# A change to a kernel

A Trainium2 kernel in raw Bass. Each change is traced through the code before it is run; then its result is given, and at the end why.

## The inputs

From the reference program:

~~~python
D_MODEL = 1024
BATCH = 1
SEQ = 512
DEPTH = 1
D_MIX = D_MODEL
ATTN_WIDTH = D_MIX // 2
SSM_WIDTH = D_MIX - ATTN_WIDTH
QK_NOPE_DIM = 128
QK_ROPE_DIM = 64
V_HEAD_DIM = 128
N_ATTN_HEADS = ATTN_WIDTH // V_HEAD_DIM
Q_RANK = D_MODEL // 4
KV_RANK = D_MODEL // 8
ROPE_THETA = 10000.0
Q_BLOCK = 128
SSM_GROUP_CH = 16
SSM_GROUPS = SSM_WIDTH // SSM_GROUP_CH
SSM_STATE = 64
DT_MIN = 1e-3
DT_MAX = 1e-1
EPS = 1e-6
SPLITS = (Q_RANK, KV_RANK, QK_ROPE_DIM, ATTN_WIDTH, SSM_WIDTH, SSM_WIDTH)
D_IN = sum(SPLITS)
DEPTH_2 = 2
HEAD_DIM = 64
N_NSA_HEADS = 8
N_NSA_KV = 2
NSA_GROUP = N_NSA_HEADS // N_NSA_KV
N_FOX_HEADS = 8
MIX_WIDTH = (N_NSA_HEADS + N_FOX_HEADS) * HEAD_DIM
N_BRANCH = 3
CMP_LEN = 32
CMP_STRIDE = 16
CMP_HIDDEN = 256
SEL_BLOCK = 64
SEL_TOPK = 16
WINDOW = 512
SEL_Q_BLOCK = 32
ROPE_THETA_2 = 500000.0
ROPE_DIMS = HEAD_DIM // 4
D_FF = 4 * D_MODEL
NORM_EPS = 1e-6
NEG_INF = -1e30
FORCED_SCORE = 1e4
NSA_Q_COLS = N_NSA_HEADS * HEAD_DIM
def setup_inputs(seed=0):
    out = dict(first_inputs(seed))
    for name, value in second_inputs(seed + 1).items():
        if name != "x":
            out[name + "_2"] = value
    return out
def setup_inputs(seed=0):
    import zlib
    import numpy as np
    out = dict(_drawn_inputs(seed))
    spreads = {}
    factors = {'s5_lam_re': 200.0,
     'b_glu': 8.0,
     'b_nsa_gate_2': 36.326,
     'cmp_pos_k_2': 8.0,
     'cmp_b1_k_2': 64.0,
     'cmp_b2_k_2': 200.0,
     'cmp_b1_v_2': 8.0,
     'cmp_b2_v_2': 6.528,
     's5_lam_im': 24.896,
     's5_log_dt': 26.168,
     's5_b_re': 34.376,
     's5_b_im': 34.432,
     's5_c_re': 34.008,
     's5_c_im': 34.472}
    for name, (base, spread) in spreads.items():
        noise = np.random.default_rng([zlib.crc32(name.encode()), seed]).standard_normal(out[name].shape)
        drawn = base * np.exp(spread * noise) if base else spread * noise
        out[name] = __import__('jax').numpy.asarray(drawn.astype(out[name].dtype))
    for name, factor in factors.items():
        out[name] = (out[name] * factor).astype(out[name].dtype)
    return out
~~~

## The kernel

This version passes the check below. Parts that the changes do not touch are left out, as marked.

~~~python
from contextlib import ExitStack
from collections import namedtuple
import numpy as np
import concourse.bass as bass
from concourse import mybir
F32 = mybir.dt.float32
F32R = mybir.dt.float32r
I32 = mybir.dt.int32
ALU = mybir.AluOpType
ACT = mybir.ActivationFunctionType
AX_X = mybir.AxisListType.X
P = 128
SEQ = 512
D = 1024
T = SEQ // P
KD = D // P
# ... lines 17 to 19 left out
WIDE = 512
G, CH, ST = 32, 16, 64
L = 8
NC = SEQ // L
NQ, GQ = 4, 8
SCALE1 = float(NOPE + ROPE1) ** -0.5
DEPTH = 2
HD = 64
# ... lines 28 to 62 left out
def constants():
# ... lines 64 to 71 left out
    c2, s2 = rope_table_2()
# ... lines 73 to 106 left out
DG = 2 * G
DQ = 2 * GQ
NK = L + 1
def one_units(a, unit, colblock, quad, t_blocks, sem):
# ... lines 111 to 113 left out
    quad("gs", [((0, 512), t_blocks(w, (c_gs, c_gs + 512)))], sem.gs_ps, T)
    quad("za", [((0, 448), t_blocks(w, (c_q, 448)))], sem.za_ps, T)
    quad("ga", [((0, 512), t_blocks(w, (c_ga, c_ga + 512)))], sem.ga_ps, T)
# ... lines 117 to 126 left out
def build(nc, a, out, first=True, second=True):
# ... lines 128 to 140 left out
    with ExitStack() as ctx:
        sem = namedtuple("Semaphores", names)(*[ctx.enter_context(nc.semaphore("s_" + n)) for n in names])
# ... lines 143 to 146 left out
        psum = ctx.enter_context(nc.psum_tensor("ps", [P, 8, 512], F32))
        ps = [psum[:, b, :] for b in range(8)]
# ... lines 149 to 153 left out
        ident, swap2 = sb("ident", P), sb("swap2", P)
# ... lines 155 to 172 left out
        BIG = sb("BIG", BIGW)
# ... lines 174 to 328 left out
        def split_lo(eng, l, j):
            u, hi, lo, whole = parts_of(l, j)
            eng.wait_ge(sem.w_hi, NSPLIT * l + j + 1)
            if j == 4 or l and j == 0:
                eng.wait_ge(sem.w_lo, NSPLIT * l + j)
# ... lines 334 to 385 left out
        def norm_evacuate(dve, v, t, low):
            g0 = R_NORM + 8 * (v - 1)
            for half in range(2):
# ... lines 389 to 391 left out
                nc.vector.tensor_tensor(
                    low[0][:, 4 * half:4 * half + 4, P * t:P * t + P],
                    ps[norm_bank(v, t, half)][:].rearrange("p (k n) -> p k n", k=4),
                    gain[:, :, None].to_broadcast([P, 4, P]), ALU.mult).then_inc(sem.x_gained, 1)
# ... lines 396 to 427 left out
        def post_factor(pool, w, t):
# ... lines 429 to 432 left out
            pool_link(nc.gpsimd.tensor_scalar(pms[:, t:t + 1], pms[:, t:t + 1], 1.0 / D, EPS, ALU.mult, ALU.add))
# ... lines 434 to 442 left out
        def post_add(dve, w, t):
            dve.wait_ge(sem.post_rstd, T * w + t + 1)
            dve.wait_ge(sem.post_y, 8 * w + order_of(w).index((t, 1)) + 1)
            nc.vector.scalar_tensor_tensor(X[:, t, :], Y[:, t, :], prstd[:, t:t + 1], X[:, t, :],
                                           ALU.mult, ALU.add).then_inc(sem.x_new, 1)
# ... lines 448 to 513 left out
        def dve_link(ins, eng=nc.vector):
            chains["dve"] += 1
            ins.then_inc(sem.dve_chain, 1)
            eng.wait_ge(sem.dve_chain, chains["dve"])
        def pool_link(ins, eng=nc.gpsimd):
            chains["pool"] += 1
            ins.then_inc(sem.pool_chain, 1)
            eng.wait_ge(sem.pool_chain, chains["pool"])
        def act_link(ins, eng=nc.scalar):
            chains["act"] += 1
            ins.then_inc(sem.act_chain, 1)
            eng.wait_ge(sem.act_chain, chains["act"])
        if first:
            GA, GS = carve(0, T, WIDE), carve(2048, T, WIDE)
            ZT = carve(4096, 4, SEQ)
            YP = carve(6144, T, WIDE)
            ZN = postg[:].rearrange("p (a n) -> p a n", a=2)
            UT = carve(9216, G, NC)
            W1 = carve(11264, DQ, P)
            M3 = carve(13312, DQ, NK * CH)
            U8 = BIG[0:NC, 11264:11264 + G * P].rearrange("p (g n) -> p g n", g=G)
            M1 = carve(15616, DQ, L * CH)
            KT = BIG[0:CH, 11264:11264 + GQ * 240].rearrange("p (g n) -> p g n", g=GQ)
            TMP = BIG[:, 17664:17664 + 1152]
            TT = carve(18816, GQ, P)
            CC, SS_ = carve(19840, DQ, NC), carve(20864, DQ, NC)
            SA, SV = carve(21888, DQ, NC), carve(22912, DQ, NC)
            B1_, B2_ = carve(23936, DQ, CH), carve(24192, DQ, CH)
            BB, BW = carve(24448, DQ, CH), carve(24704, DQ, CH)
            C1_, C2_ = carve(24960, 2, P), carve(25216, 2, P)
            CN = carve(25472, 4, P)
            AR, AI = carve(25984, NK, DG), carve(26560, NK, DG)
            WP = BIG[:, 27136:27136 + 2 * 6 * DG].rearrange("p (a n g) -> p a n g", a=2, n=6)
            YS = BIG[:, 8192:8192 + 512]
            TMP_P = BIG[:, 8704:8704 + 512]
# ... lines 549 to 554 left out
            DK = BIG[0:CH, 28400:28528].rearrange("p (g n) -> p g n", g=GQ)
# ... lines 556 to 571 left out
            swap1, turn = sb("swap1", P), sb("turn", P)
            ass, ams, ars = sb("ass", 2, T), sb("ams", T), sb("ars", 2, T)
        def one_params_dma(act):
# ... lines 575 to 578 left out
            act.dma_start(LDT, a["s5_log_dt"].rearrange("a d g -> a (d g)").to_broadcast([P, DG])).then_inc(sem.par_in, 16)
            for dst, n in ((col, "c_col"), (swap1, "c_swap1"), (turn, "c_turn")):
                act.dma_start(dst[:], a[n]).then_inc(sem.par_in, 16)
            act.dma_start(DROW, a["s5_d"][0].rearrange("(g h) -> g h", h=CH)).then_inc(sem.par_in, 16)
        def one_bc_dma(act, q):
            if q:
                act.wait_ge(sem.b_bar, q)
                act.wait_ge(sem.cT_ps, q)
            gs_ = slice(GQ * q, GQ * q + GQ)
            for d in range(2):
                re, im = (a[n][0, d, gs_].rearrange("g p h -> p g h") for n in ("s5_b_re", "s5_b_im"))
                for dst, parts in ((B1_, (re, im)), (B2_, (im, re))):
                    for o in range(2):
                        act.dma_start(dst[ST * o:ST * o + ST, GQ * d:GQ * d + GQ, :], parts[o]).then_inc(sem.bc_in, 16)
# ... lines 593 to 597 left out
        def one_pe(pe):
# ... lines 599 to 602 left out
            for i in range(2):
                nc.tensor.transpose(ps[6][:, DG * i:DG * i + DG], LAM[:, i, :], ident[0:DG, 0:DG])
            nc.tensor.transpose(ps[6][0:CH, P:P + G], DROW, ident[0:G, 0:G]).then_inc(sem.par_ps, 1)
            def natural(name, bank, m, width, done, k_from=0, k_to=KD):
                wv = block_of(name, pe, 512)
                for k in range(k_from, k_to):
                    last = nc.tensor.matmul(ps[bank][:, 0:width], HT[:, k, P * m:P * m + P], wv[:, k, 0:width],
# ... lines 610 to 630 stand in the diff
            turn_rows(pe)
            pe.wait_ge(sem.u_sb, T)
            for b in range(4):
                for g in range(8):
                    last = nc.tensor.transpose(ps[b][:, NC * g:NC * g + NC], U8[:, 8 * b + g, :], ident[0:NC, 0:NC])
                last.then_inc(sem.uT_ps, 1)
# ... lines 637 to 700 stand in the diff
            mix_pe(pe)
        def s5_pe_c(pe, q):
            pe.wait_ge(sem.bc_in, N_BC * (q + 1))
            if q:
                pe.wait_ge(sem.y_sb, q)
# ... lines 706 to 741 stand in the diff
                pe.wait_ge(sem.cT, q + 1)
                pe.wait_ge(sem.b_bar, q + 1)
                if q:
                    pe.wait_ge(sem.yp, 2 * q)
                    pe.wait_ge(sem.y_sb, q)
            else:
                pe.wait_ge(sem.tap_sb, 2 * q + 1)
            for j in range(4):
                g = 4 * b + j
                lo = ps[4][0:CH, P * j:P * j + P]
                nc.tensor.matmul(lo, BB[:, GQ + g, :], M3[:, GQ + g, CH:NK * CH], start=True, stop=True)
                nc.tensor.matmul(lo[:, P - CH:P], BB[:, g, :], M3[:, g, 0:CH], start=False, stop=True,
                                 skip_group_check=True)
                last = nc.tensor.matmul(ps[5][0:CH, 112 * j:112 * j + 112], BB[:, g, :], M3[:, g, CH:L * CH],
                                        start=True, stop=True)
            last.then_inc(sem.tap_ps, 1)
        def s5_pe_outputs(pe, q):
            pe.wait_ge(sem.toep, 128 * (q + 1))
            pe.wait_ge(sem.state, 3 * q + 3)
            for g in range(GQ):
                y = ps[5][:, NC * g:NC * g + NC]
                nc.tensor.matmul(y, TT[:, g, :], UT[:, GQ * q + g, :], start=True, stop=True)
                nc.tensor.matmul(y[:, 1:NC], M3[:, g, CH:NK * CH], SV[:, g, 0:NC - 1], start=False, stop=True,
                                 skip_group_check=True)
                last = nc.tensor.matmul(y[:, 0:NC - 1], M3[:, GQ + g, 0:L * CH], SV[:, GQ + g, 0:NC - 1][:, ::-1],
                                        start=False, stop=True, skip_group_check=True)
            last.then_inc(sem.y_ps, 1)
        def s5_pe_turn(pe, q):
            pe.wait_ge(sem.y_sb, q + 1)
            for b in range(2):
                for j in range(4):
                    g = 4 * b + j
                    last = nc.tensor.transpose(ps[4 - 2 * b][0:NC, P * j:P * j + P], YS[:, NC * g:NC * g + NC], ident[:])
                last.then_inc(sem.yT_ps, 1)
        def glu_pe(pe):
            pe.wait_ge(sem.ge, 1)
            for m in range(T):
                pe.wait_ge(sem.v1, m + 1)
                for k in range(4):
                    last = nc.tensor.transpose(ps[m][:, P * k:P * k + P], YG[:, m, P * k:P * k + P], ident[:])
# ... lines 782 to 791 left out
        def latent_pe(pe):
            wq = arrived(pe, "uq")
            pe.wait_ge(sem.turned, 4 * NQ)
            for h in range(H1):
                if h == 2:
                    pe.wait_ge(sem.yp, 2 * NQ)
# ... lines 798 to 810 left out
            for r in range(3):
                b = 6 + r % 2
                if r == 0:
                    pe.wait_ge(sem.ga, T)
# ... lines 815 to 825 left out
        def attention_pe(pe):
# ... lines 827 to 832 left out
            for u in range(NU1 + 4):
                if u < NU1:
# ... lines 835 to 837 left out
                    tok = slice(P * m, P * m + P)
# ... lines 839 to 843 left out
                if 0 <= w < NU1:
# ... lines 845 to 849 left out
                    for b in range(T):
                        last = nc.tensor.transpose(ps[3 + w % 2][:, P * b:P * b + P], PR1[:, w % 2, P * b:P * b + P], ident[:])
# ... lines 852 to 862 left out
        def mix_pe(pe):
            for i in range(8):
# ... lines 865 to 873 left out
                for k in range(4):
                    last = nc.tensor.transpose(ps[i][:, P * k:P * k + P], src[:, P * k:P * k + P], ident[:])
                last.then_inc(sem.m1ix_ps, 1)
            pe.wait_ge(sem.m1ix, 8)
            for e, (t, half) in enumerate(MIX_ORDER):
                wv = block_of(f"wo{half}", pe, 512)
                for k in range(KD):
                    last = nc.tensor.matmul(ps[in_bank(t, half)][:], HT[:, k, P * t:P * t + P], wv[:, k, :],
                                            start=(k == 0), stop=(k == KD - 1))
# ... lines 883 to 887 left out
        TT2 = nc.vector.tensor_tensor
        TS = nc.vector.tensor_scalar
        def reduce_angle(x, t1, t2):
            dve_link(TS(t1, x, 1.0 / TWO_PI, ROUND, ALU.mult, ALU.add))
            dve_link(TS(t1, t1, ROUND, None, ALU.subtract))
            for part in (PI2_A, PI2_B, PI2_C):
                dve_link(nc.vector.scalar_tensor_tensor(x, t1, -part, x, ALU.mult, ALU.add))
            dve_link(TS(t1, x, PI_SAFE, -PI_SAFE, ALU.min, ALU.max))
            dve_link(TS(t2, t1, -1.0, None, ALU.mult))
            dve_link(TT2(t2, t2, t1, ALU.max))
            return TS(t2, t2, -1.0, float(np.float32(np.pi / 2)), ALU.mult, ALU.add)
        def cmul(out_c, out_s, ac, as_, bc, bs, t1, t2):
            TT2(t1, as_, bs, ALU.mult)
            TT2(t2, as_, bc, ALU.mult)
# ... lines 902 to 904 left out
            dve_link(TT2(out_s, out_s, t2, ALU.add))
        def one_params(dve):
# ... lines 907 to 917 left out
            dve.wait_ge(sem.amp, NK)
# ... lines 919 to 925 left out
            dve_link(TT2(CRE, CRE, T2, ALU.add))
# ... lines 927 to 929 left out
            dve_link(TT2(DEN, DEN, T1, ALU.add))
# ... lines 931 to 939 left out
            while n < L:
                b = lambda v: v[:, n:n + 1, :].to_broadcast([P, n, DG])
                t1, t2 = TMP[:, 0:n * DG].rearrange("p (n g) -> p n g", g=DG), TMP[:, 512:512 + n * DG].rearrange("p (n g) -> p n g", g=DG)
                cmul(UC[:, n + 1:2 * n + 1, :], US[:, n + 1:2 * n + 1, :], UC[:, 1:n + 1, :], US[:, 1:n + 1, :], b(UC), b(US), t1, t2)
                n *= 2
            TT2(AR, UC, EA, ALU.mult)
            dve_link(TT2(AI, US, EA, ALU.mult))
            nc.vector.tensor_copy(DECAY, EA[:, L, :])
            nc.vector.tensor_copy(WP[:, 0, 0, :], UC[:, L, :])
            dve_link(nc.vector.tensor_copy(WP[:, 1, 0, :], US[:, L, :]))
            for n in range(5):
                c, s = WP[:, 0, n, :], WP[:, 1, n, :]
                cmul(WP[:, 0, n + 1, :], WP[:, 1, n + 1, :], c, s, c, s, TMP[:, 0:DG], TMP[:, DG:2 * DG])
            nc.vector.tensor_copy(T1, T1).then_inc(sem.par, 1)
# ... lines 954 to 977 stand in the diff
            TT2(four(BB), pg(CRE, CH), four(B1_), ALU.mult)
            TT2(t, pg(CIM, CH), four(B2_), ALU.mult)
            TT2(four(BW), pg(CRE, CH), four(B2_), ALU.mult)
            dve_link(TT2(t2, pg(CIM, CH), four(B1_), ALU.mult))
            TT2(four(BB), four(BB), t, ALU.add)
            dve_link(TT2(four(BW), four(BW), t2, ALU.subtract))
            TS(BW.rearrange("p g n -> p (g n)"), BW.rearrange("p g n -> p (g n)"), col[:, 2:3], None, ALU.mult)\
                .then_inc(sem.b_bar, 1)
# ... lines 986 to 1039 stand in the diff
                dve.wait_ge(sem.st_sb, 2 * q + d + 1)
                TT2(flat(SV, d), flat(CC, d), flat(SA, d), ALU.mult)
                dve.wait_ge(sem.turn_ps, 4 * q + d + 1)
                dve_link(TT2(ps[2 + d][:], ps[2 + d][:], flat(SS_, d), ALU.mult))
                TT2(flat(SV, d), flat(SV, d), ps[2 + d][:], ALU.add).then_inc(sem.turned, 1)
                dve.wait_ge(sem.turned, 4 * q + d + 1)
            def scans(d):
                for g in range(GQ):
                    dg = G * d + GQ * q + g
                    last = nc.vector.tensor_tensor_scan(SA[:, GQ * d + g, :], DECAY[:, dg:dg + 1].to_broadcast([P, NC]),
                                                        SV[:, GQ * d + g, :], 0.0, ALU.mult, ALU.add)
                last.then_inc(sem.state, 1)
            turn_back(0)
# ... lines 1053 to 1062 stand in the diff
                TT2(flat(SV, d), flat(CC, d), flat(SA, d), ALU.mult)
                dve_link(TT2(ps[2 + d][:], ps[2 + d][:], flat(SS_, d), ALU.mult))
                TT2(flat(SV, d), flat(SV, d), ps[2 + d][:], ALU.subtract).then_inc(sem.turned, 1)
                dve.wait_ge(sem.turned, 4 * q + d + 3)
            nc.vector.tensor_copy(DK[:, 0, 0:1], DK[:, 0, 0:1]).then_inc(sem.state, 1)
        def s5_outputs(act, q):
            for b in range(2):
                act.wait_ge(sem.yT_ps, 2 * q + b + 1)
                src = ps[4 - 2 * b][0:NC, :].rearrange("p (g m i n) -> p i m g n", g=4, m=T, i=2)
                for i in range(2):
                    c = CH * (GQ * q + 4 * b)
                    dst = YP[NC * i:NC * i + NC, :, c:c + 4 * CH].rearrange("p m (g n) -> p m g n", g=4)
                    last = nc.scalar.activation(dst, src[:, i, :, :, :], ACT.Copy)
                last.then_inc(sem.yp, 1)
        def one_dve(dve):
            norm_scale(dve, 0, 0)
            norm_scale(dve, 0, 1)
            for t in range(T):
                norm_evacuate_one(nc.vector, dve, t, 0)
# ... lines 1082 to 1094 stand in the diff
            dve_link(nc.vector.tensor_copy(ANG[:, 1, :].rearrange("p (i c) -> p i c", i=L), POS.rearrange("p (c i) -> p i c", i=L)))
            dve_link(TS(ang, ANG[:, 1, :], col[:, 0:1], None, ALU.mult))
            reduce_angle(ang, ROT[:, 0, :], ROT[:, 1, :]).then_inc(sem.angle, 1)
# ... lines 1098 to 1100 left out
            for r in range(3):
# ... lines 1102 to 1106 left out
                TT2(raw, ROT[:, r % 2, :], ps[b][:], ALU.add).then_inc(sem.rope_done, 1)
# ... lines 1108 to 1110 left out
            for m in range(T):
# ... lines 1112 to 1114 left out
                TT2(GTMP[:, m % 2, :], ps[4 + m][:], BGLU, ALU.add).then_inc(sem.glu_x, 1)
# ... lines 1116 to 1146 left out
            for m in range(T):
                dve.wait_ge(sem.mixer_rstd, T + m + 1)
                nc.vector.scalar_tensor_tensor(O1[:, m, :], O1[:, m, :], ars[:, 1, m:m + 1], GA[:, m, :], ALU.mult, ALU.mult)\
# ... lines 1150 to 1153 left out
        def mix1_copy(dve, i, m, row, k0):
            dve.wait_ge(sem.m1ix_ps, i + 1)
            dst = HT[:, k0:k0 + 4, :].rearrange("p k (c i) -> p k i c", i=L)[:, :, 2 * m:2 * m + 2, :]
# ... lines 1157 to 1163 left out
        def one_act(act, post_gain):
# ... lines 1165 to 1172 left out
            for k in range(NK):
# ... lines 1174 to 1183 left out
            def turned_c(q):
                act.wait_ge(sem.cT_ps, q + 1)
                if q:
# ... lines 1187 to 1194 stand in the diff
                        act.wait_ge(sem.toep, 128 * q)
                    nc.scalar.activation(W1[:, 4 * b:4 * b + 4, :], ps[b % 2][:].rearrange("p (g n) -> p g n", g=4), ACT.Copy)\
                        .then_inc(sem.w1T, 1)
            def states_out(q):
                for d in range(2):
                    act.wait_ge(sem.st_ps, 2 * q + d + 1)
                    nc.scalar.activation(SA[:, GQ * d:GQ * d + GQ, :], ps[d][:].rearrange("p (g c) -> p g c", g=GQ), ACT.Copy)\
                        .then_inc(sem.st_sb, 1)
            def taps_out(q, b):
                act.wait_ge(sem.tap_ps, 2 * q + b + 1)
                r = slice(4 * b, 4 * b + 4)
# ... lines 1206 to 1208 left out
            def toeplitz(q):
                act.wait_ge(sem.taps, q + 1)
                if q:
                    act.wait_ge(sem.y_ps, q)
                for i in range(L):
                    c = CH * (L - 1 - i)
                    act.dma_start(TT[CH * i:CH * i + CH, :, :], KT[:, :, c:c + P]).then_inc(sem.toep, 16)
            def outputs(q):
                act.wait_ge(sem.y_ps, q + 1)
                nc.scalar.activation(YS, ps[5][:], ACT.Copy).then_inc(sem.y_sb, 1)
            def gs(m):
                act.wait_ge(sem.gs_ps, m + 1)
# ... lines 1221 to 1230 stand in the diff
                nc.scalar.activation(JUNK_Z[:, 0:128], src[:, 256:384], ACT.Square, accum_out=zss[:, 1:2]).then_inc(sem.za_sq, 1)
                act.wait_ge(sem.za_sq, m + 1)
                if m >= 2:
                    act.wait_ge(sem.znT_ps, m - 1)
                nc.scalar.activation(z[:, 384:448], src[:, 384:448], ACT.Copy)
                nc.scalar.activation(z[:, 448:512], src[:, 384:448], ACT.Copy)
                act.wait_ge(sem.za_rstd, m + 1)
                nc.scalar.activation(z[:, 0:256], src[:, 0:256], ACT.Copy, scale=zrs[:, m, 0:1])
# ... lines 1239 to 1245 stand in the diff
                last.then_inc(sem.znT, 1)
            turned_c(0)
# ... lines 1248 to 1301 stand in the diff
            act.wait_ge(sem.yp, 2 * NQ)
            nc.scalar.activation(YG, YP, ACT.Gelu_apprx_tanh).then_inc(sem.ge, 1)
            for h in range(H1):
# ... lines 1305 to 1334 left out
                act.wait_ge(sem.mixer_sq, T + m)
                nc.scalar.activation(JUNK1, O1[:, m, :], ACT.Square, accum_out=ass[:, 1, m:m + 1]).then_inc(sem.mixer_sq, 1)
            mix_to_norm_act(act, 0, mixed(0), HL_IN, lambda i: split_hi(act, 0, i))
# ... lines 1338 to 1360 stand in the diff
                    pool_link(nc.gpsimd.tensor_scalar(ams[:, m:m + 1], ass[:, o, m:m + 1], 1.0 / WIDE, EPS, ALU.mult, ALU.add))
                    nc.gpsimd.tensor_tensor(ars[:, o, m:m + 1], ams[:, m:m + 1], neghalf[:, 0:1], ALU.pow).then_inc(sem.mixer_rstd, 1)
            mix_to_norm_pool(pool, 0, HL_IN, lambda: [split_lo(pool, 0, j) for j in range(4)])
# ... lines 1364 to 1369 left out
        def q_of(kind, h, t):
            tok = slice(P * t, P * t + P)
# ... lines 1372 to 1386 left out
        def two_pe(pe, l):
# ... lines 1388 to 1392 left out
            def wide_product(bank, j, low, tok=slice(0, SEQ)):
                w = split(pe, l, j)
                for k in range(KD):
                    last = product(bank[:, tok], [v[:, P * k:P * k + P] for v in w],
                                   [v[:, k, tok] for v in (HT_R, low[1])], k == 0, k == KD - 1)
                return last
            def natural(n, t, name, width):
                bank_free(n)
                for k in range(KD):
                    w = split(pe, l, (0 if name == "n1" else 12) + k // 2)
                    if name != "n1":
                        w = [v.rearrange("p (k c) -> p k c", c=512) for v in w]
                    x = [v[:, k, P * t:P * t + P] for v in (HT_R, HL_IN[1])]
                    last = product(proj_bank(n)[:, 0:width], x, [v[:, k % 2, :] for v in w], k == 0, k == KD - 1)
                last.then_inc(sem.proj, 1)
# ... lines 1408 to 1439 left out
            def forget_transpose():
# ... lines 1441 to 1443 left out
                for t in range(T):
                    last = nc.tensor.transpose(ps[7][0:8, P * t:P * t + P], gf[:, t, NGATE:NGATE + 8], ident[:])
# ... lines 1446 to 1456 left out
            def cmp_transpose(t):
# ... lines 1458 to 1460 left out
                for g in range(KVG):
                    last = nc.tensor.transpose(ps[5][:, P * g:P * g + P], CP[:, g, :], ident[:])
# ... lines 1463 to 1475 left out
            for n in range(4):
                pe.wait_ge(sem.hT, 8 * v + 2 * n + 2)
                natural(n, n, "n1", 288)
# ... lines 1479 to 1498 left out
            for n in range(12, 16):
                natural(n, n - 12, "n2", 512)
# ... lines 1501 to 1562 left out
            for e, (t, half) in enumerate(MIX_ORDER):
                if e == 1:
                    pe.wait_ge(sem.o_sb, NH * (l + 1))
                for k in range(KD):
                    pe.wait_ge(sem.mixT_lo, KD * l + k + 1)
# ... lines 1568 to 1769 left out
        def two_dve(dve, l):
# ... lines 1771 to 1774 left out
            def rotate(m):
# ... lines 1776 to 1778 left out
                if m < 2:
                    dst = (ksT, kwT)[m]
                    for g in range(KVG):
                        for o in range(2):
                            a_, b_ = slice(HD * g, HD * g + HD), slice(HD * o, HD * o + HD)
# ... lines 1784 to 1804 left out
            def cmp_softmax(t):
# ... lines 1806 to 1819 left out
                nc.vector.tensor_tensor(pv, pv, csum[:, :, None].to_broadcast([P, NH, 32]), ALU.mult).then_inc(sem.cs_p, 1)
# ... lines 1821 to 1841 left out
            nc.vector.tensor_tensor_scan(ffc[:], ones[0:8, 0:1].to_broadcast([8, SEQ]), ffz[:], 0.0, ALU.mult, ALU.add).then_inc(sem.ff_cum, 1)
# ... lines 1843 to 1865 left out
            def masked_least(u, o):
# ... lines 1867 to 1870 left out
                nc.vector.tensor_tensor_reduce(s_bank(u, o)[:, 0:w], s_bank(u, o)[:, 0:w], tri[:, SEQ - w:SEQ], 1.0,
                                               3.0e38, ALU.add, ALU.min, mn[:, i:i + 1]).then_inc(sem.s_masked, 1)
# ... lines 1873 to 1883 left out
            def mixed_rows(group):
                dve.wait_ge(sem.o_ps, NU2 * l + last_unit(group) + 1)
                dst, src = HL_MIX[0][:, group, :], o_bank(group)[:]
                if group < NH // 2:
                    nc.vector.tensor_tensor(dst, src, CO[:, group, :], ALU.add).then_inc(sem.o_sb, 1)
# ... lines 1889 to 1952 left out
        def two_pool(pool, l):
# ... lines 1954 to 1984 left out
            def mix_lo(k):
                pool.wait_ge(sem.mixT_hi, KD * l + k + 1)
# ... lines 1987 to 2045 left out
        def turn_rows(pe):
            pe.wait_ge(sem.rows_in, N_ROWS)
            nc.tensor.transpose(ps[4][:, 0:ROWS], rows[:], ident[:]).then_inc(sem.cols_ps, 1)
# ... lines 2049 to 2115 left out
        def _(act):
            act.dma_start(ident[:], a["c_ident"]).then_inc(sem.consts_in, 16)
            def post_gain(w, src):
                if w:
                    act.wait_ge(sem.post_y, 8 * w)
                act.dma_start(postg[:], src.to_broadcast([P, D])).then_inc(sem.postgain_in, 16)
# ... lines 2122 to 2134 left out
        def _(pe):
            pe.wait_ge(sem.consts_in, 16)
            pe.wait_ge(sem.const_set, 6)
            if first:
                pe.wait_ge(sem.rows_in, N_ROWS1)
                nc.tensor.transpose(ps[7][:, 0:R_NORM], rows1[:], ident[0:R_NORM, 0:R_NORM]).then_inc(sem.cols_ps, 1)
# ... lines 2141 to 2186 left out
~~~

## The check

Each version is built for the chip and then run in the instruction-level simulator with its race detector on. The run must end, and the outputs must be finite and agree with the reference within bounds. A version can fail by a data race, a semaphore race, a deadlock, NaN or inf, wrong values, a read of memory that it has not written, or a refusal by the build. The simulator fills memory that was never written with NaN and refuses most reads of bytes that still belong to an earlier tile. The race detector takes semaphore waits and drains, with what follows from them, as order. Queue order serves between TensorE's matmuls and transposes, except in the row-tile case below; on another engine it does not order a compute instruction's write after an earlier compute instruction's read, whatever the distance. It also counts as data races, when nothing orders them, two engines on one PSUM bank and 32-partition quadrant, reads included; two matmuls from different row tiles of one tiling mode into one bank and quadrant; and two Pool instructions in which different Q7 cores both read or both write the same 16 partitions, the cores being counted from each operand's start partition. A wait on an engine's compute instruction covers its earlier compute instructions. Most reads of SBUF or PSUM bytes last written under another tensor's name are refused, padding included.

## Change 1, to the kernel above

~~~diff
--- before.py
+++ after.py
@@ -610,21 +610,29 @@
                                             start=(k == 0), stop=(k == KD - 1))
                 if k_to == KD:
                     last.then_inc(done, 1)
-            def gs(m, *part):
-                if m >= 2:
+            def gs(m, k_from=0, k_to=KD):
+                if m >= 2 and k_from == 0:
                     pe.wait_ge(sem.gs, m - 1)
-                natural("gs", 6 + m % 2, m, 512, sem.gs_ps, *part)
-            def za(m, *part):
-                if m < 2:
-                    pe.wait_ge(sem.gs, m + 3)
-                else:
-                    pe.wait_ge(sem.znT, m - 1)
-                natural("za", 6 + m % 2, m, 448, sem.za_ps, *part)
+                natural("gs", 6 + m % 2, m, 512, sem.gs_ps, k_from, k_to)
+            def za(m, k_from=0, k_to=KD):
+                if k_from == 0:
+                    if m < 2:
+                        pe.wait_ge(sem.gs, m + 3)
+                    else:
+                        pe.wait_ge(sem.znT, m - 1)
+                natural("za", 6 + m % 2, m, 448, sem.za_ps, k_from, k_to)
             def zT(m):
                 pe.wait_ge(sem.zn, m + 1)
                 for k in range(4):
                     last = nc.tensor.transpose(ps[6 + m % 2][:, P * k:P * k + P], ZN[:, m % 2, P * k:P * k + P], ident[:])
                 last.then_inc(sem.znT_ps, 1)
+            def ga(m, k_from=0, k_to=KD):
+                if k_from == 0:
+                    if m < 2:
+                        pe.wait_ge(sem.znT, m + 3)
+                    else:
+                        pe.wait_ge(sem.ga, m - 1)
+                natural("ga", 6 + m % 2, m, 512, sem.ga_ps, k_from, k_to)
             for m in range(T):
                 natural("u", m, m, 512, sem.u_ps)
             s5_pe_c(pe, 0)
@@ -637,64 +645,76 @@
             pe.wait_ge(sem.par_exp, 1)
             gs(0)
             pe.wait_ge(sem.uT, 4)
-            s5_pe_front(pe, 0)
-            gs(1)
+            s5_pe_front(pe, 0, 0)
+            gs(1, 0, 4)
+            s5_pe_front(pe, 0, 1)
+            gs(1, 4, 6)
             s5_pe_states(pe, 0)
             s5_pe_taps(pe, 0, 0)
+            gs(1, 6, 7)
             s5_pe_taps(pe, 0, 1)
-            gs(2, 0, 4)
-            s5_pe_minus_i(pe, 0, 1)
+            gs(1, 7, 8)
+            s5_pe_minus_i(pe, 0, 1, 0)
+            s5_pe_minus_i(pe, 0, 1, 1)
+            gs(2)
             s5_pe_outputs(pe, 0)
+            s5_pe_front(pe, 1, 0)
             s5_pe_c(pe, 1)
+            s5_pe_front(pe, 1, 1)
             s5_pe_turn(pe, 0)
-            gs(2, 4)
-            gs(3)
-            za(0)
-            s5_pe_front(pe, 1)
+            gs(3, 0, 2)
             s5_pe_states(pe, 1)
+            gs(3, 2, 8)
+            za(0, 0, 4)
             s5_pe_taps(pe, 1, 0)
+            za(0, 4, 5)
+            s5_pe_taps(pe, 1, 1)
+            za(0, 5, 6)
+            s5_pe_minus_i(pe, 1, 1, 0)
+            s5_pe_minus_i(pe, 1, 1, 1)
+            za(0, 6, 8)
+            za(1, 0, 6)
+            s5_pe_outputs(pe, 1)
+            s5_pe_front(pe, 2, 0)
+            s5_pe_c(pe, 2)
+            s5_pe_front(pe, 2, 1)
+            s5_pe_turn(pe, 1)
+            za(1, 6, 8)
             zT(0)
-            s5_pe_taps(pe, 1, 1)
-            za(1, 0, 4)
-            s5_pe_minus_i(pe, 1, 1)
-            s5_pe_outputs(pe, 1)
-            s5_pe_c(pe, 2)
-            s5_pe_turn(pe, 1)
-            za(1, 4)
+            s5_pe_states(pe, 2)
             za(2)
             zT(1)
-            pe.wait_ge(sem.znT, 2)
-            natural("ga", 7, 0, 512, sem.ga_ps)
-            s5_pe_front(pe, 2)
-            s5_pe_states(pe, 2)
+            za(3, 0, 1)
             s5_pe_taps(pe, 2, 0)
+            za(3, 1, 2)
+            s5_pe_taps(pe, 2, 1)
+            za(3, 2, 3)
+            s5_pe_minus_i(pe, 2, 1, 0)
+            s5_pe_minus_i(pe, 2, 1, 1)
+            za(3, 3, 8)
             zT(2)
-            s5_pe_taps(pe, 2, 1)
-            pe.wait_ge(sem.znT, 3)
-            natural("za", 6, 3, 448, sem.za_ps, 0, 4)
-            s5_pe_minus_i(pe, 2, 1)
+            ga(0, 0, 2)
             s5_pe_outputs(pe, 2)
+            s5_pe_front(pe, 3, 0)
             s5_pe_c(pe, 3)
+            s5_pe_front(pe, 3, 1)
             s5_pe_turn(pe, 2)
-            natural("za", 6, 3, 448, sem.za_ps, 4)
-            pe.wait_ge(sem.ga, 1)
-            natural("ga", 7, 1, 512, sem.ga_ps)
-            pe.wait_ge(sem.zn, 4)
-            for k in range(4):
-                last = nc.tensor.transpose(ps[6][:, P * k:P * k + P], ZN[:, 1, P * k:P * k + P], ident[:])
-            last.then_inc(sem.znT_ps, 1)
-            pe.wait_ge(sem.ga, 2)
-            natural("ga", 7, 2, 512, sem.ga_ps)
-            s5_pe_front(pe, 3)
+            ga(0, 2, 4)
+            zT(3)
             s5_pe_states(pe, 3)
+            ga(0, 4, 8)
+            ga(1, 0, 6)
             s5_pe_taps(pe, 3, 0)
+            ga(1, 6, 7)
             s5_pe_taps(pe, 3, 1)
-            pe.wait_ge(sem.znT, 4)
-            natural("ga", 6, 3, 512, sem.ga_ps, 0, 4)
-            s5_pe_minus_i(pe, 3, 1)
+            ga(1, 7, 8)
+            s5_pe_minus_i(pe, 3, 1, 0)
+            s5_pe_minus_i(pe, 3, 1, 1)
+            ga(2)
             s5_pe_outputs(pe, 3)
-            natural("ga", 6, 3, 512, sem.ga_ps, 4)
+            ga(3, 0, 2)
             s5_pe_turn(pe, 3)
+            ga(3, 2, 8)
             latent_pe(pe)
             glu_pe(pe)
             attention_pe(pe)
@@ -706,36 +726,36 @@
             for j in range(4):
                 last = nc.tensor.transpose(ps[5][:, P * j:P * j + P], CN[:, j, :], ident[:])
             last.then_inc(sem.cT_ps, 1)
-        def s5_pe_front(pe, q):
-            pe.wait_ge(sem.m1, 2 * q + 2)
+        def s5_pe_front(pe, q, d):
+            pe.wait_ge(sem.m1, 2 * q + d + 1)
             if q:
                 pe.wait_ge(sem.st_sb, 2 * q)
-            for b in range(4):
-                if b >= 2:
+            for b in (2 * d, 2 * d + 1):
+                if d:
                     pe.wait_ge(sem.w1T, 4 * q + b - 1)
                 for j in range(4):
                     last = nc.tensor.transpose(ps[b % 2][:, P * j:P * j + P], M1[:, 4 * b + j, :], ident[:])
                 last.then_inc(sem.m1T_ps, 1)
-        def s5_pe_minus_i(pe, q, r):
+        def s5_pe_minus_i(pe, q, r, d):
+            if r == 0:
+                pe.wait_ge(sem.st_sb, 2 * q + d + 1)
+                if q:
+                    pe.wait_ge(sem.yp, 2 * q)
+            else:
+                pe.wait_ge(sem.state, 3 * q + d + 1)
+                pe.wait_ge(sem.turned, 4 * q + d + 1)
+            nc.tensor.matmul(ps[2 + d][:], turn[:], SA[:, GQ * d:GQ * d + GQ, :].rearrange("p g c -> p (g c)"),
+                             start=True, stop=True).then_inc(sem.turn_ps, 1)
+        def s5_pe_states(pe, q):
             for d in range(2):
-                if r == 0:
-                    pe.wait_ge(sem.st_sb, 2 * q + d + 1)
-                    if q:
-                        pe.wait_ge(sem.yp, 2 * q)
-                else:
-                    pe.wait_ge(sem.state, 3 * q + d + 1)
-                    pe.wait_ge(sem.turned, 4 * q + d + 1)
-                nc.tensor.matmul(ps[2 + d][:], turn[:], SA[:, GQ * d:GQ * d + GQ, :].rearrange("p g c -> p (g c)"),
-                                 start=True, stop=True).then_inc(sem.turn_ps, 1)
-        def s5_pe_states(pe, q):
-            pe.wait_ge(sem.w1T, 4 * (q + 1))
-            for d in range(2):
+                pe.wait_ge(sem.w1T, 4 * q + 3 + d)
                 for g in range(GQ):
                     u = UT[:, GQ * q + g, :]
                     last = nc.tensor.matmul(ps[d][:, NC * g:NC * g + NC], W1[:, GQ * d + g, :], u[:, ::-1] if d else u,
                                             start=True, stop=True)
                 last.then_inc(sem.st_ps, 1)
-            s5_pe_minus_i(pe, q, 0)
+            for d in range(2):
+                s5_pe_minus_i(pe, q, 0, d)
         def s5_pe_taps(pe, q, b):
             if b == 0:
                 pe.wait_ge(sem.m3, 2 * q + 2)
@@ -954,24 +974,30 @@
             dve.wait_ge(sem.par, 1)
         def by_group(v, q, d):
             return v[:, :, G * d + GQ * q:G * d + GQ * q + GQ].rearrange("p k g -> p g k")
-        def s5_prepare(dve, q):
+        def by_state(q):
             def pg(v, width):
                 w = v.rearrange("p (d g) -> p d g", d=2)[:, :, GQ * q:GQ * q + GQ]
                 return w[:, :, :, None].to_broadcast([P, 2, GQ, width])
-            four = lambda v: v.rearrange("p (d g) n -> p d g n", d=2)
+            return pg
+        four = lambda v: v.rearrange("p (d g) n -> p d g n", d=2)
+        def s5_phases(dve, q):
+            pg = by_state(q)
             if q:
-                dve.wait_ge(sem.state, 3 * q)
+                dve.wait_ge(sem.m1, 2 * q + 2)
             nc.vector.memset(CC[:, :, 0:1], 1.0)
             dve_link(nc.vector.memset(SS_[:, :, 0:1], 0.0))
             for s in range(6):
                 n = 2 ** s
                 t = TMP[:, 0:DQ * n].rearrange("p (d g n) -> p d g n", d=2, n=n)
-                t2 = four(SA)[:, :, :, 0:n]
+                t2 = TMP[:, 512:512 + DQ * n].rearrange("p (d g n) -> p d g n", d=2, n=n)
                 wc, ws = pg(WP[:, 0, s, :], n), pg(WP[:, 1, s, :], n)
                 cmul(four(CC)[:, :, :, n:2 * n], four(SS_)[:, :, :, n:2 * n], four(CC)[:, :, :, 0:n], four(SS_)[:, :, :, 0:n],
                      wc, ws, t, t2)
+        def s5_weights(dve, q):
+            pg = by_state(q)
             dve.wait_ge(sem.bc_in, N_BC * (q + 1))
             if q:
+                dve.wait_ge(sem.state, 3 * q)
                 dve.wait_ge(sem.tap_ps, 2 * q)
             t = TMP[:, 0:DQ * CH].rearrange("p (d g n) -> p d g n", d=2, n=CH)
             t2 = TMP[:, 512:512 + DQ * CH].rearrange("p (d g n) -> p d g n", d=2, n=CH)
@@ -986,54 +1012,40 @@
             dve.wait_ge(sem.b_bar, q + 1)
             if q:
                 dve.wait_ge(sem.m1T_ps, 4 * q)
-            dve_link(s5_inputs(nc.vector, dve_link, q, 0, TMP[:, 0:GQ * P], GQ))
-            s5_inputs(nc.vector, dve_link, q, 1, TMP[:, 0:GQ // 2 * P], GQ // 2).then_inc(sem.m1, 1)
-            dve.wait_ge(sem.m1, 2 * q + 2)
-        def s5_inputs(eng, link, q, d, temp, n, first_group=0):
+            for d in range(2):
+                s5_inputs(q, d).then_inc(sem.m1, 1)
+                dve.wait_ge(sem.m1, 2 * q + d + 1)
+        def s5_inputs(q, d):
             step = slice(L - 1, None, -1) if d == 0 else slice(0, L)
-            b_ = slice(GQ * d + first_group, GQ * d + first_group + n)
+            b_ = slice(GQ * d, GQ * d + GQ)
             m = M1[:, b_, :].rearrange("p g (k n) -> p g k n", n=CH)
-            t = temp.rearrange("p (g k n) -> p g k n", g=n, n=CH)
-            ar, ai = (by_group(v, q, d)[:, first_group:first_group + n, step][:, :, :, None].to_broadcast([P, n, L, CH]) for v in (AR, AI))
-            bb, bw = (v[:, b_, None, :].to_broadcast([P, n, L, CH]) for v in (BB, BW))
-            eng.tensor_tensor(m, ar, bb, ALU.mult)
-            link(eng.tensor_tensor(t, ai, bw, ALU.mult))
-            last = eng.tensor_tensor(M1[:, b_, :].rearrange("p g n -> p (g n)"), M1[:, b_, :].rearrange("p g n -> p (g n)"),
-                                     temp, ALU.add)
-            return last
+            t = TMP[:, 0:GQ * P].rearrange("p (g k n) -> p g k n", g=GQ, n=CH)
+            ar, ai = (by_group(v, q, d)[:, :, step][:, :, :, None].to_broadcast([P, GQ, L, CH]) for v in (AR, AI))
+            bb, bw = (v[:, b_, None, :].to_broadcast([P, GQ, L, CH]) for v in (BB, BW))
+            TT2(m, ar, bb, ALU.mult)
+            dve_link(TT2(t, ai, bw, ALU.mult))
+            return TT2(M1[:, b_, :].rearrange("p g n -> p (g n)"), M1[:, b_, :].rearrange("p g n -> p (g n)"),
+                       TMP[:, 0:GQ * P], ALU.add)
         def s5_taps_basis(dve, q):
             dve.wait_ge(sem.uT_ps, 4)
             if q:
                 dve.wait_ge(sem.y_ps, q)
             dve.wait_ge(sem.cT, q + 1)
-            dve_link(s5_powers(nc.vector, dve_link, q, 0, TMP[:, 0:GQ * NK * CH], GQ))
-            s5_powers(nc.vector, dve_link, q, 1, TMP[:, 0:GQ // 2 * NK * CH], GQ // 2).then_inc(sem.m3, 1)
-            dve.wait_ge(sem.m3, 2 * q + 2)
-        def s5_powers(eng, link, q, d, temp, n, first_group=0):
+            for d in range(2):
+                s5_powers(q, d).then_inc(sem.m3, 1)
+                dve.wait_ge(sem.m3, 2 * q + d + 1)
+        def s5_powers(q, d):
             step = slice(0, NK) if d == 0 else slice(NK - 1, None, -1)
-            b_ = slice(GQ * d + first_group, GQ * d + first_group + n)
+            b_ = slice(GQ * d, GQ * d + GQ)
             m = M3[:, b_, :].rearrange("p g (k n) -> p g k n", n=CH)
-            t = temp.rearrange("p (g k n) -> p g k n", g=n, n=CH)
-            ar, ai = (by_group(v, q, d)[:, first_group:first_group + n, step][:, :, :, None].to_broadcast([P, n, NK, CH]) for v in (AR, AI))
-            c1, c2 = (v[:, d, :].rearrange("p (g n) -> p g n", g=GQ)[:, first_group:first_group + n, None, :].to_broadcast([P, n, NK, CH])
+            t = TMP[:, 0:GQ * NK * CH].rearrange("p (g k n) -> p g k n", g=GQ, n=CH)
+            ar, ai = (by_group(v, q, d)[:, :, step][:, :, :, None].to_broadcast([P, GQ, NK, CH]) for v in (AR, AI))
+            c1, c2 = (v[:, d, :].rearrange("p (g n) -> p g n", g=GQ)[:, :, None, :].to_broadcast([P, GQ, NK, CH])
                       for v in (C1_, C2_))
-            eng.tensor_tensor(m, ar, c1, ALU.mult)
-            link(eng.tensor_tensor(t, ai, c2, ALU.mult))
-            last = eng.tensor_tensor(M3[:, b_, :].rearrange("p g n -> p (g n)"), M3[:, b_, :].rearrange("p g n -> p (g n)"),
-                                     temp, ALU.add)
-            return last
-        def s5_pool_inputs(pool, q):
-            pool.wait_ge(sem.b_bar, q + 1)
-            if q:
-                pool.wait_ge(sem.m1T_ps, 4 * q)
-            s5_inputs(nc.gpsimd, pool_link, q, 1, TMP_P, GQ // 2, GQ // 2).then_inc(sem.m1, 1)
-        def s5_pool_powers(pool, q):
-            pool.wait_ge(sem.cT, q + 1)
-            pool.wait_ge(sem.uT_ps, 4)
-            if q:
-                pool.wait_ge(sem.y_ps, q)
-            s5_powers(nc.gpsimd, pool_link, q, 1, SV.rearrange("p g c -> p (g c)")[:, 0:GQ // 2 * NK * CH], GQ // 2, GQ // 2)\
-                .then_inc(sem.m3, 1)
+            TT2(m, ar, c1, ALU.mult)
+            dve_link(TT2(t, ai, c2, ALU.mult))
+            return TT2(M3[:, b_, :].rearrange("p g n -> p (g n)"), M3[:, b_, :].rearrange("p g n -> p (g n)"),
+                       TMP[:, 0:GQ * NK * CH], ALU.add)
         def s5_main(dve, q):
             flat = lambda v, d: v[:, GQ * d:GQ * d + GQ, :].rearrange("p g c -> p (g c)")
             def turn_back(d):
@@ -1053,10 +1065,10 @@
             scans(0)
             dve_link(TT2(DK, ident[0:CH, None, 0:CH].to_broadcast([CH, GQ, CH]),
                          DT_[:, GQ * q:GQ * q + GQ, None].to_broadcast([CH, GQ, CH]), ALU.mult))
+            turn_back(1)
+            scans(1)
             dve.wait_ge(sem.tap_sb, 2 * q + 2)
             TT2(KT[:, :, P - CH:P], KT[:, :, P - CH:P], DK, ALU.add).then_inc(sem.taps, 1)
-            turn_back(1)
-            scans(1)
             for d in range(2):
                 dve.wait_ge(sem.state, 3 * q + d + 1)
                 dve.wait_ge(sem.turn_ps, 4 * q + d + 3)
@@ -1082,13 +1094,15 @@
                 if t + 2 < T:
                     norm_scale(dve, 0, t + 2)
             one_params(dve)
-            s5_prepare(dve, 0)
+            s5_phases(dve, 0)
+            s5_weights(dve, 0)
             copy_cols(dve)
             s5_taps_basis(dve, 0)
             for q in range(NQ):
                 s5_main(dve, q)
                 if q + 1 < NQ:
-                    s5_prepare(dve, q + 1)
+                    s5_weights(dve, q + 1)
+                    s5_phases(dve, q + 1)
                     s5_taps_basis(dve, q + 1)
             dve.wait_ge(sem.pos_in, 32)
             ang = ANG[:, 0, :]
@@ -1187,8 +1201,8 @@
                     act.wait_ge(sem.m3, 2 * q)
                 nc.scalar.activation(C1_.rearrange("p a n -> p (a n)"), ps[5][:, 0:256], ACT.Copy, scale=col[:, 3:4])
                 nc.scalar.activation(C2_.rearrange("p a n -> p (a n)"), ps[5][:, 256:512], ACT.Copy, scale=-1.0).then_inc(sem.cT, 1)
-            def weights_turned(q):
-                for b in range(4):
+            def weights_turned(q, d):
+                for b in (2 * d, 2 * d + 1):
                     act.wait_ge(sem.m1T_ps, 4 * q + b + 1)
                     if q and b == 0:
                         act.wait_ge(sem.st_ps, 2 * q)
@@ -1221,10 +1235,10 @@
                 nc.scalar.activation(GS[:, m, :], ps[6 + m % 2][:], ACT.Silu).then_inc(sem.gs, 1)
             def ga(m):
                 act.wait_ge(sem.ga_ps, m + 1)
-                nc.scalar.activation(GA[:, m, :], ps[6 if m == 3 else 7][:], ACT.Silu).then_inc(sem.ga, 1)
+                nc.scalar.activation(GA[:, m, :], ps[6 + m % 2][:], ACT.Silu).then_inc(sem.ga, 1)
             def za(m):
                 act.wait_ge(sem.za_ps, m + 1)
-                src, z = ps[6 + (m % 2 if m < 3 else 0)], ZN[:, m % 2, :]
+                src, z = ps[6 + m % 2], ZN[:, m % 2, :]
                 if m:
                     act.wait_ge(sem.za_rstd, m)
                 act_link(nc.scalar.activation(JUNK_Z[:, 0:256], src[:, 0:256], ACT.Square, accum_out=zss[:, 0:1]))
@@ -1239,7 +1253,7 @@
                 nc.scalar.activation(z[:, 256:384], src[:, 256:384], ACT.Copy, scale=zrs[:, m, 1:2]).then_inc(sem.zn, 1)
             def zT(m):
                 act.wait_ge(sem.znT_ps, m + 1)
-                src = ps[6 + (m % 2 if m < 3 else 0)]
+                src = ps[6 + m % 2]
                 for k in range(4):
                     last = nc.scalar.activation(ZT[:, k, P * m:P * m + P], src[:, P * k:P * k + P], ACT.Copy,
                                                 scale=cols[:, R_QN + k:R_QN + k + 1] if k < 3 else 1.0)
@@ -1248,54 +1262,58 @@
             for b in range(4):
                 act.wait_ge(sem.uT_ps, b + 1)
                 nc.scalar.activation(UT[:, 8 * b:8 * b + 8, :], ps[b][:].rearrange("p (g c) -> p g c", g=8), ACT.Copy).then_inc(sem.uT, 1)
+            weights_turned(0, 0)
             gs(0)
-            weights_turned(0)
-            gs(1)
+            weights_turned(0, 1)
             states_out(0)
             taps_out(0, 0)
             taps_out(0, 1)
+            gs(1)
             toeplitz(0)
+            gs(2)
             outputs(0)
+            weights_turned(1, 0)
             turned_c(1)
+            weights_turned(1, 1)
             s5_outputs(act, 0)
-            gs(2)
+            states_out(1)
             gs(3)
-            za(0)
-            weights_turned(1)
-            states_out(1)
             taps_out(1, 0)
-            zT(0)
             taps_out(1, 1)
             toeplitz(1)
+            za(0)
             outputs(1)
+            weights_turned(2, 0)
             turned_c(2)
+            weights_turned(2, 1)
             s5_outputs(act, 1)
             za(1)
+            zT(0)
+            states_out(2)
             za(2)
             zT(1)
-            ga(0)
-            weights_turned(2)
-            states_out(2)
             taps_out(2, 0)
-            zT(2)
             taps_out(2, 1)
             toeplitz(2)
+            za(3)
+            zT(2)
             outputs(2)
+            weights_turned(3, 0)
             turned_c(3)
+            weights_turned(3, 1)
             s5_outputs(act, 2)
-            za(3)
-            ga(1)
             zT(3)
+            states_out(3)
+            ga(0)
             post_gain(0, a["post_norm_g"])
-            ga(2)
-            weights_turned(3)
-            states_out(3)
             taps_out(3, 0)
             taps_out(3, 1)
             toeplitz(3)
+            ga(1)
+            ga(2)
             outputs(3)
+            s5_outputs(act, 3)
             ga(3)
-            s5_outputs(act, 3)
             act.wait_ge(sem.state, 3 * NQ)
             act.dma_start(POS, a["positions"].to_broadcast([P, SEQ])).then_inc(sem.pos_in, 16)
             act.dma_start(BGLU, a["b_glu"].to_broadcast([P, WIDE])).then_inc(sem.pos_in, 16)
@@ -1338,23 +1356,13 @@
         def one_pool(pool):
             for t in range(T):
                 norm_rstd(pool, 0, t)
-            s5_pool_inputs(pool, 0)
-            s5_pool_powers(pool, 0)
             def za(m):
                 pool.wait_ge(sem.za_sq, m + 1)
                 pool_link(nc.gpsimd.tensor_scalar(zms[:, 0:1], zss[:, 0:1], 1.0 / Q_RANK, EPS, ALU.mult, ALU.add))
                 pool_link(nc.gpsimd.tensor_scalar(zms[:, 1:2], zss[:, 1:2], 1.0 / KV_RANK, EPS, ALU.mult, ALU.add))
                 nc.gpsimd.tensor_tensor(zrs[:, m, :], zms, neghalf[:, 0:2], ALU.pow).then_inc(sem.za_rstd, 1)
-            s5_pool_inputs(pool, 1)
-            za(0)
-            s5_pool_powers(pool, 1)
-            za(1)
-            s5_pool_inputs(pool, 2)
-            za(2)
-            s5_pool_powers(pool, 2)
-            za(3)
-            s5_pool_inputs(pool, 3)
-            s5_pool_powers(pool, 3)
+            for m in range(T):
+                za(m)
             for o in range(2):
                 for m in range(T):
                     pool.wait_ge(sem.mixer_sq, T * o + m + 1)
~~~

### Trace

1. Hunks in order.
- PE helpers: `gs`, `za` and the new `ga` take `k_from, k_to` and wait only at `k_from == 0`; banks are 6 + m % 2.
- PE sequence: reordered, with front and minus_i split by `d`.
- `s5_pe_front(q, d)`: banks 0/1, sems m1, w1T, m1T_ps. `s5_pe_states`: a w1T wait per `d`.
- DVE: `s5_prepare` becomes `s5_phases` (CC, SS_, TMP) and `s5_weights` (BB, BW, M1). DVE makes all of M1 and M3; the Pool halves go.
- `s5_main`: the KT add moves after `scans(1)`. `one_dve`: weights before phases for q+1.
- ACT: `weights_turned(q, d)`, banks 6 + m % 2, new order. Pool: only norm_rstd and za before the mixer.

2. Banks 6/7 on PE. gs(2) waits gs>=1 and gs(3) gs>=2. za(0) (bank 6) waits gs>=3, so ACT has read gs(2). za(1) waits gs>=4. za(2) waits znT>=1, za(3) znT>=2. zT(m) waits zn>=m+1, and `zn` is incremented by the last ACT read of that bank in `za`. ga(0) waits znT>=3, ga(1) znT>=4, ga(2) ga>=1, ga(3) ga>=2. Each names the last reader of the same bank. The split pieces of one accumulation are interleaved only with matmuls into banks 0-5, or into the other of 6/7, so no start clears a partial sum: the clear covers one bank, as the Trainium skill's PSUM page states. ACT's `6 + m % 2` agrees in gs, za, zT and ga.

3. Banks 0/1. front(q,0) writes b=0,1 after `st_sb, 2 * q`; front(q,1) waits w1T>=4q+1 for b=2 and >=4q+2 for b=3, which are ACT's reads of b=0 and b=1. States d=0 writes bank 0 after w1T>=4q+3 (b=2 read) and reads W1 groups 0-7, which are b=0,1; d=1 waits 4q+4 and reads groups 8-15. Does the weaker d=0 wait expose anything? ACT may still be reading bank 1 for b=3, while PE writes only bank 0. No.

4. W1 shares BIG 11264 with KT. weights_turned(q,0) waits st_ps>=2q and toep>=128q at b == 0; the `d=1` call follows on the same queue after those waits have been met. KT writes in taps_out wait tap_ps, which follows states on PE and so covers its W1 reads. Ordered.

5. M1 and M3 counts. Formerly DVE +1 and Pool +1; now the loops `for d in range(2)` give +2 on DVE. front(1,0) waits m1>=3, front(1,1) m1>=4; taps(1,0) waits m3>=4. With one writer, a count now names a particular half, so waiting for d=0 alone is sound. M1 rewrites wait m1T_ps>=4q; M3 rewrites wait y_ps>=q, and uT_ps>=4 for the U8 bytes. TMP use is GQ*NK*CH = 1152 elements, exactly TMP (17664 to 18816, where TT starts). Each half is followed by a wait before TMP is reused.

6. Phases. The new t2 is TMP[:, 512:512+16n], n up to 32, so it ends at 1024, and t ends at 512: disjoint. Does phases(q) overwrite CC or SS_ while main(q-1) reads them? weights(q) runs first and waits `state, 3 * q`, whose last increment (the DK copy) follows those reads. TMP between weights and phases is ordered by m1>=2q+2, and between phases and the next user by cmul's last `dve_link`. For q=0, phases follows par>=1 and weights follows that link.

7. SA is no longer DVE scratch. states_out(q) writes SA; the earlier readers are DVE main(q-1) and PE minus_i. The chain is state 3q, then weights(q) m1, PE m1T_ps, ACT w1T, PE st_ps, ACT. It orders DVE, and PE's reads precede st_ps on PE. Holds.

8. KT add. It reads DK, and the closing `tensor_copy(DK...)` writes DK[0,0]. Queue order does not protect a DVE write after a read, and turn_back(1)'s waits no longer follow the add. After the add, though, the d loop issues `dve_link(TT2(ps[2 + d]...))`, whose wait covers the earlier add. The KT bytes themselves are read by the toeplitz DMA only after `taps`. That closes it. minus_i(q,1,1) now needs only state 3q+2 and turned 4q+2, both before the tap_sb wait.

9. SV: turn_back in main(q) writes what outputs(q-1) read. taps_basis(q) waits y_ps>=q before it. The final writes to SV wait state 3q+d+1, after the scans' reads.

10. Pool. With the s5 work gone, za(m+1) rewrites zms, which za(m)'s pow reads. Is the pow finished? Pool waits za_sq>=m+2, and ACT's za(m+1) waits `za_rstd, m` (its own index) before squaring, so the pow's increment precedes it. ams/ars are other tensors.

11. Deadlock walk, q=0. PE: gs(0), front(0,0), gs(1,0,4), front(0,1). ACT: weights_turned(0,0) gives w1T 1,2; gs(0) has gs_ps 1; weights_turned(0,1); states_out(0); taps_out; gs(1) has gs_ps 2 from PE's piece 7-8, placed before minus_i. toeplitz(0) waits taps 1, which needs tap_sb 2, turn_ps 2 and DVE only. gs(2) is issued on PE before outputs(0). No circle.

12. q=1. PE front(1,0) needs m1 3, from weights(1) after main(0) and bc_in; one_bc_dma(1) needs b_bar 1 and cT_ps 1, both past. Its caller is not printed, and the full ACT hunk shows no call moved. front(1,1) needs w1T 6, from ACT's weights_turned(1,0), ahead of turned_c(1). c(1) waits y_sb 1 and protects bank 5. turn(0) precedes states(1), and ACT's s5_outputs(0) precedes states_out(1), so minus_i's yp>=2 is met. za(0,0,4) needs gs 3, already made. ACT za(0) needs za_ps 1, issued before outputs(1).

13. q=2. ACT: s5_outputs(1), za(1), zT(0), states_out(2). PE issues za(1,6,8) and zT(0) before states(2); zT(0) needs zn 1, past. za(2) and zT(1) match. za(3,0,1) needs znT 2, which ACT gives before taps_out(2,0). ga(0,0,2) needs znT 3: ACT reaches zT(2) after toeplitz(2) and za(3), with za(3) and zT(2) already on PE. Met.

14. q=3. ACT zT(3) precedes states_out(3), and PE zT(3) precedes states(3). ACT ga(0) has ga_ps 1 before taps(3,0). post_gain(0) overwrites ZN's bytes (`postg`) after ACT's znT_ps>=4, past PE's reads. ga(2) is on PE before outputs(3); ga(3,0,2) needs ga 2, which ACT makes before outputs(3). ACT s5_outputs(3) needs turn(3), queued after that. latent_pe waits turned 16, yp 8 and `ga, T`.

15. Bank 4. turn_rows' result is read by copy_cols on DVE before taps_basis(0), so taps(0,0)'s m3>=2 covers it. Legality: the new operands repeat the d=0 shapes on DVE, all in SBUF. `four`, `by_state`, `TT2` and `dve_link` are defined before use.

16. Weighing. No fault was found. The riskiest access is the DK self-copy after the moved KT add, closed by the `dve_link` in the d loop; next is CC in phases, closed by `state, 3 * q`. What remains is the unseen block_of and the caller of one_bc_dma. The forecast is a pass.

Verdict before the run: it passes the check (chance of passing: 88 in 100).

### Result

The version passed the check. It also gave the right result on a Trainium2 chip.

## Why change 1 passed

A near version failed with a data race:

~~~text
RaceCondition: Single-core race (core 0)
WRITE(BIG) without proper synchronization with prior op READ(BIG) which is DVE instruction #219, but this WRITE is only synchronized with DVE instructions through #211.
Prior Instruction I-13533 : DVE TensorTensor out=[dt.float32@BIG_set+20865:[[28672, 128], [64, 16]]] in=[dt.float32@BIG_set+20865:[[28672, 128], [64, 16]], dt.float32@BIG_set+21888:[[28672, 128], [64, 16]]] op=AluOpType.add  update:S[s_dve_chain]++1
Current Instruction I-1896 : ACT Activation wait:S[s_st_ps]>=3 out=[dt.float32@BIG_set+21888:[[28672, 128], [1, 512]]] in=[dt.float32@ps_set:[[4096, 128], [1, 512]], 0, 1, 0] func=ActivationFunctionType.Copy  update:S[s_st_sb]++1
~~~

From that version to this one:

~~~diff
--- before.py
+++ after.py
@@ -990,5 +990,5 @@
                 n = 2 ** s
                 t = TMP[:, 0:DQ * n].rearrange("p (d g n) -> p d g n", d=2, n=n)
-                t2 = four(SA)[:, :, :, 0:n]
+                t2 = TMP[:, 512:512 + DQ * n].rearrange("p (d g n) -> p d g n", d=2, n=n)
                 wc, ws = pg(WP[:, 0, s, :], n), pg(WP[:, 1, s, :], n)
                 cmul(four(CC)[:, :, :, n:2 * n], four(SS_)[:, :, :, n:2 * n], four(CC)[:, :, :, 0:n], four(SS_)[:, :, :, 0:n],
~~~

The place most exposed was the scratch buffer of `s5_phases`. The old `s5_prepare` ran the phase loop before the M1 products, so the later `m1` increments also covered its reads of SA. Now `s5_weights(dve, q + 1)` releases `m1` first and `s5_phases(dve, q + 1)` runs afterwards. From `m1`, PE goes on through `s5_pe_front`, ACT's `w1T` and `s5_pe_states` to `st_ps`, and `states_out` writes SA. Nothing on that chain follows the phase loop.

The near version kept `t2 = four(SA)[:, :, :, 0:n]`. Its message names the pair: a DVE add at 20865 (SS_, n = 1) reading 21888, the start of SA, against ACT's copy into 21888 waiting `s_st_ps` >= 3, which is q = 1, d = 0. ACT was ordered only through DVE #211, likely the last M1 add, while the read is #219.

In this version `t2 = TMP[:, 512:512 + DQ * n]` ends at 512 + 16 * 32 = 1024, beside `t`, which ends at 512, inside TMP's 1152. ACT's copy never writes TMP.

The deciding rule, from the message and the check, is that a semaphore wait, and a chain that goes on from it, does not order what comes after the increment on its engine.

The trace in hindsight. The forecast was right. Step 7 decided it: with SA no longer scratch, its chain from `state` through `m1`, `m1T_ps`, `w1T` and `st_ps` covers every earlier DVE read of SA. Step 6 gives the other half, t2 and t disjoint in TMP. Step 16 ranks the DK copy as the riskiest access, whereas the near version's race is on SA; DK stays closed by step 8's `dve_link`. Steps 4 and 15 lean on the left-out bodies of `taps_out` and `copy_cols`, and step 12 on the unprinted caller of `one_bc_dma`. The simulator pass settles those doubts for the check, and the chip run gave the right result.

To carry over. When a block is moved behind the increment that used to cover it, list every buffer it borrows as scratch and check that the next engine to write that buffer waits on something issued after the block.
